# A change to a kernel

A Trainium2 kernel in raw Bass. Each change is traced through the code before it is run; then its result is given, and at the end why.

## The inputs

From the reference program:

~~~python
D_MODEL = 1024
BATCH = 1
SEQ = 256
DEPTH = 1
RET_HEADS = 4
RET_QK_DIM = 128
RET_V_DIM = 256
RET_CHUNK = 128
ROPE_BASE = 10000.0
MOBA_HEADS = 8
MOBA_HEAD_DIM = 128
MOBA_BLOCK = 256
MOBA_TOPK = 3
MOBA_Q_CHUNK = 16
D_FF = 2816
CONV_WIDTH = 3
NORM_EPS = 1e-6
RET_QK = RET_HEADS * RET_QK_DIM
RET_V = RET_HEADS * RET_V_DIM
MOBA_W = MOBA_HEADS * MOBA_HEAD_DIM
IN_SPLITS = (RET_QK, RET_QK, RET_V, RET_V, MOBA_W, MOBA_W, MOBA_W)
D_IN = RET_QK * 2 + RET_V * 2 + MOBA_W * 3
kernel_name = "hybrid_retention_moba_convffn"
_drawn_inputs = setup_inputs
def setup_inputs(seed: int = 0) -> dict:
    key = jax.random.key(seed)
    ks = jax.random.split(key, 18)
    f32 = jnp.float32
    def nrm(k, shape, fan_in):
        return jax.random.normal(k, shape, f32) * (fan_in ** -0.5)
    def gain(k, shape):
        return 1.0 + 0.02 * jax.random.normal(k, shape, f32)
    def small(k, shape):
        return 0.02 * jax.random.normal(k, shape, f32)
    L = DEPTH
    return {
        "x": jax.random.normal(ks[0], (BATCH, SEQ, D_MODEL), f32),
        "attn_norm": gain(ks[1], (L, D_MODEL)),
        "w_in": nrm(ks[2], (L, D_MODEL, D_IN), D_MODEL),
        "ret_norm_gain": gain(ks[3], (L, RET_V)),
        "ret_norm_bias": small(ks[4], (L, RET_V)),
        "moba_q_gain": gain(ks[5], (L, MOBA_HEAD_DIM)),
        "moba_k_gain": gain(ks[6], (L, MOBA_HEAD_DIM)),
        "w_ret_o": nrm(ks[7], (L, RET_V, D_MODEL), RET_V),
        "w_moba_o": nrm(ks[8], (L, MOBA_W, D_MODEL), MOBA_W),
        "w_gate": nrm(ks[9], (L, D_MODEL, 2 * D_MODEL), D_MODEL),
        "b_gate": small(ks[10], (L, 2 * D_MODEL)),
        "w_out": nrm(ks[11], (L, D_MODEL, D_MODEL), D_MODEL),
        "ffn_norm": gain(ks[12], (L, D_MODEL)),
        "w_up": nrm(ks[13], (L, D_MODEL, 2 * D_FF), D_MODEL),
        "conv_w": nrm(ks[14], (L, CONV_WIDTH, 2 * D_FF), CONV_WIDTH),
        "conv_b": small(ks[15], (L, 2 * D_FF)),
        "w_down": nrm(ks[16], (L, D_FF, D_MODEL), D_FF),
    }
def setup_inputs(seed=0):
    import zlib
    import numpy as np
    out = dict(_drawn_inputs(seed))
    spreads = {}
    factors = {'attn_norm': 3.532,
     'ret_norm_gain': 8.0,
     'ret_norm_bias': 8.0,
     'moba_q_gain': 8.0,
     'moba_k_gain': 8.0,
     'b_gate': 8.0,
     'ffn_norm': 12.365,
     'conv_b': 12.013}
    for name, (base, spread) in spreads.items():
        noise = np.random.default_rng([zlib.crc32(name.encode()), seed]).standard_normal(out[name].shape)
        drawn = base * np.exp(spread * noise) if base else spread * noise
        out[name] = __import__('jax').numpy.asarray(drawn.astype(out[name].dtype))
    for name, factor in factors.items():
        out[name] = (out[name] * factor).astype(out[name].dtype)
    return out
~~~

## The kernel

This version passes the check below. Parts that the changes do not touch are left out, as marked.

~~~python
import math
import numpy as np
import concourse.bass as bass
from concourse import mybir
from contextlib import ExitStack
P = 128
SEQ, D = 256, 1024
NT = SEQ // P
KT = D // P
RET_HEADS, RET_QK, RET_V = 4, 128, 256
MOBA_HEADS, HEAD = 8, 128
D_FF = 2816
EPS = 1e-6
BLOCK_COLS = 512
HALF_ELEMS = 2048
SLOTS = 4
SHIFT = 8
# ... lines 18 to 24 stand in the diff
MASKED = -3.0e38
(V_R0, V_R1, Q_R, K_R, G_R0, G_R1, Q_M0, Q_M1, K_M0, K_M1, V_M0, V_M1,
 GATE_R0, GATE_R1, RET_O0, RET_O1, GATE_M0, GATE_M1, MOBA_O0, MOBA_O1,
 OUT0, OUT1, UP0) = range(23)
TOKEN_BLOCKS = (V_R0, V_R1, G_R0, G_R1, Q_M0, Q_M1, K_M0, K_M1, V_M0, V_M1, OUT0, OUT1)
DOWN_FIRST_HALF = 2 * (UP0 + UP_BLOCKS)
OUT_PIECES = ((0, 0, 512), (0, 512, 1024), (1, 0, 512), (1, 512, 768), (1, 768, 1024))
HALVES = DOWN_FIRST_HALF + DOWN_HALVES
UNITS = {}
for _name, _count in (("inv_row", 1), ("ret_scores", 4), ("ret_out", 4), ("scores0", 4), ("scores1", 4),
                      ("moba_out0", 2), ("moba_out1", 2), ("h2_t0", 2), ("h2_t1", 2)):
    UNITS[_name] = (sum(c for _, c in UNITS.values()), _count)
def unit(name, j):
    return UNITS[name][0] + j
COL_Q_GAIN, COL_K_GAIN, COL_RET_GAIN, COL_RET_BIAS, COL_GATE_BIAS, COL_CONV = 0, 1, 2, 10, 18, 34
CONV_COLS = 16 * UP_BLOCKS
COLS = COL_CONV + CONV_COLS
def hybrid_layer(nc, x, x_chan0, x_chan1, x_chan2, x_chan3, weights, gain_row_in, cols, ident_in, mask_in, rotary_in, decay_in, out):
    f32 = mybir.dt.float32
    f32r = mybir.dt.float32r
    u16 = mybir.dt.uint16
    ALU = mybir.AluOpType
    ACT = mybir.ActivationFunctionType
    x_view = x.rearrange("(t p) d -> p t d", p=P)
    out_view = out.rearrange("(t p) d -> p t d", p=P)
    with ExitStack() as ctx:
        def sb(name, shape, dt=f32):
            return ctx.enter_context(nc.sbuf_tensor(name, shape, dt))
        def sem(name):
            return ctx.enter_context(nc.semaphore(name))
        raw = [sb(f"w_raw{r}", [P, HALF_ELEMS]) for r in range(SLOTS)]
        inv_x = sb("inv_x", [P, 2])
        h_hi = sb("h_hi", [P, KT, SEQ], f32r)
        h_lo = sb("h_lo", [P, KT, SEQ], f32r)
        a_hi = sb("a_hi", [P, D_FF // P, SEQ], f32r)
        a_lo = sb("a_lo", [P, D_FF // P, SEQ], f32r)
# ... lines 61 to 78 left out
        x_head = sb("xs", [P, 2 * KT + 2048])
        w_pair = [w_pair0, w_pair1, w_pair2, w_pair3]
        xs, gain_col = x_head[:, 2 * KT:], x_head[:, 0:KT]
# ... lines 82 to 89 left out
        ret_t = area[:, 0:2048].rearrange("p (k s) -> p k s", k=KT)
        gates = area[:, 0:2048].rearrange("p (k s) -> p k s", k=KT)
        qr_t = area[:, 2048:3072].rearrange("p (h s) -> p h s", h=RET_HEADS)
        kr_t = area[:, 3072:4096].rearrange("p (h s) -> p h s", h=RET_HEADS)
        v_r = [part[:, KT:2 * KT, :].rearrange("p (t h) d -> p t h d", t=NT) for part in (a_hi, a_lo)]
# ... lines 95 to 98 left out
        g_t = area[:, 6144:8192].rearrange("p (k s) -> p k s", k=KT)
# ... lines 100 to 103 left out
        u_in = area[:, 0:2 * 4 * (PAD + SEQ)].rearrange("p (b m s) -> p b m s", b=2, m=4)
        conv = area[:, 2064:2064 + 2048].rearrange("p (b m s) -> p b m s", b=2, m=4)
        xg_hi, xg_lo = a_hi[:, 0:KT, :], a_lo[:, 0:KT, :]
        square_out = a_hi[:, 2 * KT:2 * KT + 4, :].rearrange("p k s -> p (k s)")
        square_out2 = a_lo[:, 2 * KT:2 * KT + 4, :].rearrange("p k s -> p (k s)")
        discard = a_hi[:, 2 * KT:2 * KT + 4, :].rearrange("p k (i c) -> p (k i) c", c=P)
        prod = conv[:, :, 2:4, :]
        x_tok = xs[:, :].rearrange("p (t d) -> p t d", t=NT)
        x_t = xs[:, :].rearrange("p (k s) -> p k s", k=KT)
        hn_t = area[:, 2048:4096].rearrange("p (k s) -> p k s", k=KT)
        y_tok = ys[:, :].rearrange("p (t d) -> p t d", t=NT)
        qn = xs[:, :].rearrange("p (b t d) -> p b t d", b=2, t=NT)
        ret_probs = xs[:, 0:1536].rearrange("p (h s) -> p h s", h=4)
        probs = [xs[:, 0:1536].rearrange("p (h s) -> p h s", h=4),
                 ys[:, 0:1536].rearrange("p (h s) -> p h s", h=4)]
        merged = ys[:, :].rearrange("p (k s) -> p k s", k=KT)
        ret_planes = [area[:, 1024 * t:1024 * t + 1024].bitcast(u16) for t in range(NT)]
        ret_turned = [area[:, 2048 + 1024 * t:3072 + 1024 * t].bitcast(u16) for t in range(NT)]
        up_planes = [[part.bitcast(u16) for part in parts]
                     for parts in ([y_tok[:, t, 512:1024] for t in range(NT)],
                                   [area[:, 6160 + 512 * t:6672 + 512 * t] for t in range(NT)])]
        up_turned = [[area[:, 4112 + 1024 * jj + 512 * t:4624 + 1024 * jj + 512 * t].bitcast(u16) for t in range(NT)]
                     for jj in range(2)]
        PAIR = 2 * 3 * P
        pair_planes = [[area[:, 3584:3584 + PAIR], area[:, 5120:5120 + PAIR]], [xs[:, 0:PAIR], area[:, 5120:5120 + PAIR]]]
        pair_turned = [[area[:, 4352:4352 + PAIR], area[:, 2048:2048 + PAIR]],
                       [xs[:, PAIR:2 * PAIR], area[:, 3584:3584 + PAIR]]]
        planes = [part.bitcast(u16).rearrange("p (t w c) -> p t w c", t=NT, w=2)
                  for part in (area[:, 4096:5120], ys[:, 0:1024], area[:, 4096:5120], area[:, 5120:6144])]
        turned = [part.bitcast(u16).rearrange("p (t w h s) -> p t w h s", t=NT, w=2, h=4)
                  for part in (area[:, 5120:6144], ys[:, 1024:2048], ys[:, 0:1024], xs[:, 0:1024])]
        gate_tok = [area[:, 4096 + 1024 * q:5120 + 1024 * q].rearrange("p (t d) -> p t d", t=NT) for q in range(2)]
        gate_planes = [area[:, 6144 + 1024 * q:7168 + 1024 * q].bitcast(u16).rearrange("p (t w c) -> p t w c", t=NT, w=2)
                       for q in range(2)]
        gate_turned = [part.bitcast(u16).rearrange("p (t w m s) -> p t w m s", t=NT, w=2, m=4)
                       for part in (area[:, 2048:3072], xs[:, 1024:2048])]
        JOIN_ORDER = (0, 2, 3, 1)
        bank = [ctx.enter_context(nc.psum_tensor(f"bank{i}", [P, 512], f32)) for i in range(8)]
        raw_loaded = [sem(f"raw_loaded{r}") for r in range(SLOTS)]
        head_loaded = {(n, q): raw_loaded[n] if q == cuts[-2] else sem(f"head_loaded{n}{q}")
                       for n, cuts in enumerate(HEAD_CUTS) for q in cuts[:-1]}
        x_chan_loaded = [sem(f"x_chan_loaded{c}") for c in range(len(X_PIECES))]
        xg_hi_ready = sem("xg_hi_ready")
        xg_lo_ready = sem("xg_lo_ready")
        hn_ready = sem("hn_ready")
        warm_done = sem("warm_done")
        hi_ready = sem("hi_ready")
        lo_ready = sem("lo_ready")
        piece_hi = sem("piece_hi")
        piece_lo = sem("piece_lo")
        half_used = sem("half_used")
        bank_read = [sem(f"bank_read{s}") for s in range(2)]
        unit_made = sem("unit_made")
        unit_read = [sem(f"unit_read{k}") for k in range(4)]
        x_loaded = [sem(f"x_loaded{t}") for t in range(NT)]
        ident_loaded = sem("ident_loaded")
        rotary_loaded = sem("rotary_loaded")
        tables_loaded = sem("tables_loaded")
        x_again = sem("x_again")
        gain2_loaded = sem("gain2_loaded")
        zeros_ready = sem("zeros_ready")
        sums_x = [sem(f"sums_x{t}") for t in range(NT)]
        inv_x_ready = sem("inv_x_ready")
        h_hi_ready = sem("h_hi_ready")
        h_ready = sem("h_ready")
        rot_ready = sem("rot_ready")
        v_hi_ready = sem("v_hi_ready")
        ret_p_hi_ready = sem("ret_p_hi_ready")
        ret_p_split = sem("ret_p_split")
        gn_stats_ready = sem("gn_stats_ready")
        gn_rstd_ready = sem("gn_rstd_ready")
        sums_qk = sem("sums_qk")
        inv_qk_ready = sem("inv_qk_ready")
        ret_affine = sem("ret_affine")
        ret_gated = sem("ret_gated")
        ret_hi_ready = sem("ret_hi_ready")
        ret_split = sem("ret_split")
        neg_max_ready = sem("neg_max_ready")
        exp_done = sem("exp_done")
        probs_ready = sem("probs_ready")
        pair_planes_ready = sem("pair_planes_ready")
# ... lines 185 to 194 left out
        up_summed = sem("up_summed")
        h2_hi_ready = sem("h2_hi_ready")
        pads_ready = sem("pads_ready")
        up_planes_ready = sem("up_planes_ready")
        up_was_turned = [[sem(f"up_was_turned{jj}{t}") for t in range(NT)] for jj in range(2)]
        up_in_ready = sem("up_in_ready")
        up_scaled = sem("up_scaled")
        conv_gate_done = sem("conv_gate_done")
        silu_done = sem("silu_done")
        prod_ready = sem("prod_ready")
        a_hi_ready = sem("a_hi_ready")
        a_split = sem("a_split")
        piece_summed = sem("piece_summed")
        last_columns_added = sem("last_columns_added")
        out_ready = sem("out_ready")
        stored = sem("stored")
        planes_ready = sem("planes_ready")
        heads_turned = [[sem(f"heads_turned{q}{t}") for t in range(NT)] for q in range(4)]
        heads_joined = sem("heads_joined")
        keys_scaled = sem("keys_scaled")
        gate_planes_ready = sem("gate_planes_ready")
        gate_was_turned = [[sem(f"gate_was_turned{q}{t}") for t in range(NT)] for q in range(2)]
        gates_joined = sem("gates_joined")
        ret_planes_ready = sem("ret_planes_ready")
        ret_turned_done = [sem(f"ret_turned_done{t}") for t in range(NT)]
        ret_joined = sem("ret_joined")
        gains_ready = sem("gains_ready")
        dve_step = sem("dve_step")
        pool_step = sem("pool_step")
        def ubank(u):
            return bank[4 + u % 4]
        def wait_unit_read(eng, u):
            eng.wait_ge(unit_read[u % 4], u // 4 + 1)
        def wait_bank_read(eng, b, j):
            eng.wait_ge(bank_read[b % 2], 2 * (b // 2) + j + 1)
        def block_bank(b, j):
            return bank[2 * (b % 2) + j]
        def value_bank(b, t):
            return (bank[6 + t] if b == V_R0 else block_bank(b, t))[:, :]
        def w_parts(n, r=None):
            r = n % SLOTS if r is None else r
            moving = not isinstance(n, int) or n // 2 in TOKEN_BLOCKS or n >= 2 * UP0
            first = SHIFT if moving else 0
            return [w_pair[r][:, first + HALF_ELEMS * i:first + HALF_ELEMS * i + HALF_ELEMS] for i in range(2)]
        block = ctx.enter_context(nc.Block())
        @block.sync
        def _(sp):
            def load_quarters(n, q0):
                q1 = q0 + HEAD_CUTS[n][1]
                part = weights[n, 32 * q0:32 * q1, :].rearrange("g (s c) -> (g s) c", c=512 * (q1 - q0))
# ... lines 245 to 253 stand in the diff
            load_quarters(0, 1)
            load_quarters(1, 1)
            load_x_chan(2, x_chan2)
            for q in (2, 3):
                for n in (0, 1):
                    load_quarters(n, q)
            load_x_chan(3, x_chan3)
            for q in (0, 2):
                for n in (2, 3):
                    load_quarters(n, q)
                if q == 0:
                    for t in range(NT):
                        sp.dma_start(y_tok[:, t, :], x_view[:, t, :]).then_inc(x_loaded[t], 16)
            sp.dma_start(ident[:, :], ident_in).then_inc(ident_loaded, 16)
            for r in range(SLOTS):
                sp.wait_ge(lo_ready, r + 1)
                sp.dma_start(raw[r][:, :], weights[SLOTS + r]).then_inc(raw_loaded[r], 16)
                if r == 0:
                    sp.dma_start(rotary, rotary_in).then_inc(rotary_loaded, 16)
                if r == SLOTS - 1:
                    sp.dma_start(decay, decay_in).then_inc(tables_loaded, 16)
                    sp.dma_start(mask[:, :], mask_in).then_inc(tables_loaded, 16)
                    sp.dma_start(col[:, :], cols).then_inc(tables_loaded, 16)
            def turn_heads(q):
                for t in range(NT):
                    sp.wait_ge(planes_ready, 2 * q + t + 1)
                    if q == 2:
                        sp.wait_ge(heads_turned[1][0], 16)
                        sp.wait_ge(heads_turned[1][1], 16)
                    sp.dma_start(turned[q][:, t].rearrange("p w h s -> p (w h) s"),
                                 planes[q][:, t].rearrange("p w c -> p (w c)"), transpose=True)\
                        .then_inc(heads_turned[q][t], 16)
            def turn_pairs(g):
                for j in range(2):
                    sp.wait_ge(pair_planes_ready, 2 * g + j + 1)
                    if g:
                        sp.wait_ge(pair_was_turned[0][0], 16)
                    sp.dma_start(pair_turned[g][j].bitcast(u16).rearrange("p (b s) -> p b s", s=P),
                                 pair_planes[g][j].bitcast(u16), transpose=True).then_inc(pair_was_turned[g][j], 16)
            LAST_TURN = 2 * GATE_R1 + 9
            def turn_gates(q):
                for t in range(NT):
                    sp.wait_ge(gate_planes_ready, 2 * q + t + 1)
                    sp.dma_start(gate_turned[q][:, t].rearrange("p w m s -> p (w m) s"),
                                 gate_planes[q][:, t].rearrange("p w c -> p (w c)"), transpose=True)\
                        .then_inc(gate_was_turned[q][t], 16)
            def turn_ret(t):
                sp.wait_ge(ret_planes_ready, t + 1)
                for c in range(2):
                    sp.dma_start(ret_turned[t][:, 1024 * c:1024 * c + 1024].rearrange("p (b s) -> p b s", s=P),
# ... lines 304 to 309 left out
            for n in range(2 * SLOTS, LAST_TURN + 1):
                sp.wait_ge(lo_ready, n - SLOTS + 1)
                sp.dma_start(raw[n % SLOTS][:, :], weights[n]).then_inc(raw_loaded[n % SLOTS], 16)
# ... lines 313 to 320 left out
            def load_rounds(first, end):
                with sp.Fori(first, end) as i:
                    for r in range(SLOTS):
                        sp.wait_ge(lo_ready, i * SLOTS + (r + 1))
                        sp.dma_start(raw[r][:, :], weights[i * SLOTS + (r + SLOTS)]).then_inc(raw_loaded[r], 16)
            def turn_up(b, t):
                sp.wait_ge(up_planes_ready, 2 * b + t + 1)
                if b >= 2:
                    sp.wait_ge(up_in_ready, 2 * (b - 2) + t + 1)
                sp.dma_start(up_turned[b % 2][t].rearrange("p (b s) -> p b s", s=P), up_planes[b % 2][t], transpose=True)\
# ... lines 331 to 333 left out
            for n in range(UP_LOADS, HALVES):
                sp.wait_ge(lo_ready, n - SLOTS + 1)
                sp.dma_start(raw[n % SLOTS][:, :], weights[n]).then_inc(raw_loaded[n % SLOTS], 16)
# ... lines 337 to 339 left out
            for q, (t, c0, c1) in enumerate(OUT_PIECES):
                sp.wait_ge(out_ready, q + 1)
                sp.dma_start(out_view[:, t, c0:c1], y_tok[:, t, c0:c1]).then_inc(stored, 16)
            sp.wait_ge(stored, 16 * len(OUT_PIECES))
        @block.gpsimd
        def _(pool):
# ... lines 346 to 350 left out
            def inv_sqrt(dst, src, factor, width):
                step(nc.gpsimd.tensor_scalar(dst, src, factor, EPS, ALU.mult, ALU.add))
# ... lines 353 to 384 left out
            for q in range(4):
# ... lines 386 to 390 left out
                if q == 0:
                    pool.wait_ge(tables_loaded, 48)
                    nc.gpsimd.tensor_tensor(col[:, COL_K_GAIN:COL_K_GAIN + 1], col[:, COL_K_GAIN:COL_K_GAIN + 1],
                                            col[:, COL_Q_GAIN:COL_Q_GAIN + 1], ALU.mult).then_inc(gains_ready, 1)
# ... lines 395 to 409 left out
            for t in range(NT):
                pool.wait_ge(sums_x2, 2 * t + 1)
                step(nc.gpsimd.tensor_scalar(inv_x2[:, t:t + 1], ss_x2[:, 2 * t:2 * t + 1], 1.0 / D, EPS,
                                             ALU.mult, ALU.add))
                pool.wait_ge(sums_x2, 2 * t + 2)
                step(nc.gpsimd.tensor_scalar(inv_x2[:, t:t + 1], ss_x2[:, 2 * t + 1:2 * t + 2], 1.0 / D,
                                             inv_x2[:, t:t + 1], ALU.mult, ALU.add))
                nc.gpsimd.tensor_tensor(inv_x2[:, t:t + 1], inv_x2[:, t:t + 1], neg_half[:, 0:1], ALU.pow)\
                    .then_inc(inv_x2_ready, 1)
            for b in range(UP_BLOCKS):
                for t in range(NT):
                    wait_bank_read(pool, UP0 + b, t)
                    if b >= 2:
                        pool.wait_ge(up_was_turned[b % 2][t], 16 * (b // 2))
                    nc.gpsimd.tensor_copy(up_planes[b % 2][t].rearrange("p (w c) -> p w c", w=2),
                                          y_tok[:, t, 0:512].bitcast(u16).rearrange("p (c w) -> p w c", w=2))\
                        .then_inc(up_planes_ready, 1)
        @block.tensor
        def _(pe):
            mm = nc.tensor.matmul
            def wait_bank_free(b):
                if b > Q_R:
                    wait_bank_read(pe, b - 2, 1)
            def start_unit(name, j):
                u = unit(name, j)
                if u >= 4:
                    wait_unit_read(pe, u - 4)
                return ubank(u)
            def token_half(out_banks, n, tiles, first, last):
                hi, lo = (w.rearrange("p (k c) -> p k c", k=4) for w in w_parts(n))
                for kk, t in [(kk, t) for kk in range(4) for t in range(NT)]:
                    k = tiles[kk]
                    s_hi, s_lo = (part[:, k, P * t:P * t + P] for part in (h_hi, h_lo))
                    o = out_banks[t][:, :]
                    mm(o, s_hi, hi[:, kk, :], start=(first and kk == 0), stop=False)
                    mm(o, s_hi, lo[:, kk, :], start=False, stop=False)
                    ins = mm(o, s_lo, hi[:, kk, :], start=False, stop=(last and kk == 3))
                return ins
            def value_products(k):
                for b in (V_R0, V_R1):
                    n, kk = 2 * (k // 4) + b, k % 4
                    hi, lo = (w[:, 512 * kk:512 * kk + 512] for w in w_parts(n))
                    if b == V_R0:
                        pe.wait_ge(xg_hi_ready, k + 1)
                    pe.wait_ge(piece_hi, 2 * k + b + 1)
                    for t in range(NT):
                        mm(value_bank(b, t), xg_hi[:, k, P * t:P * t + P], hi, start=(k == 0), stop=False)
                    if b == V_R0:
                        pe.wait_ge(xg_lo_ready, k + 1)
                    for t in range(NT):
                        mm(value_bank(b, t), xg_lo[:, k, P * t:P * t + P], hi, start=False, stop=False)
                    if kk < 3:
                        pe.wait_ge(piece_lo, 2 * (3 * (k // 4) + kk) + b + 1)
                    else:
                        pe.wait_ge(lo_ready, n + 1)
                    for t in range(NT):
                        ins = mm(value_bank(b, t), xg_hi[:, k, P * t:P * t + P], lo, start=False, stop=(k == KT - 1))
                    if kk == 3:
                        ins.then_inc(half_used, 1)
            def token_block(b):
                for h in range(2):
                    n = 2 * b + h
                    pe.wait_ge(lo_ready, n + 1)
                    if b == G_R0:
                        pe.wait_ge(h_ready, h + 1)
                    if h == 0:
                        wait_bank_free(b)
                    token_half([block_bank(b, t) for t in range(NT)], n, range(4 * h, 4 * h + 4), h == 0, h == 1)\
                        .then_inc(half_used, 1)
            def channel_half(banks, n, slot, r_hi, r_lo, h):
                hi, lo = (w.rearrange("p (k c) -> p k c", k=4) for w in w_parts(n, slot))
                for m in range(4):
                    o = banks[m // 2][:, SEQ * (m % 2):SEQ * (m % 2) + SEQ]
                    for kk in range(4):
                        k = 4 * h + kk
                        s_hi, s_lo = hi[:, kk, P * m:P * m + P], lo[:, kk, P * m:P * m + P]
                        mm(o, s_hi, r_hi[:, k, :], start=(k == 0 and m % 2 == 0), stop=False)
                        mm(o, s_hi, r_lo[:, k, :], start=False, stop=False)
                        ins = mm(o, s_lo, r_hi[:, k, :], start=False, stop=(k == KT - 1 and m % 2 == 1))
                return ins
            def channel_block(b, r_hi, r_lo, between=None):
# ... lines 491 to 499 left out
            def transposes(name, j, pieces):
                o = start_unit(name, j)
                for c, piece in enumerate(pieces):
                    ins = nc.tensor.transpose(o[:, P * c:P * c + P], piece, ident[:, :])
# ... lines 504 to 511 left out
            keep_warm(WARM_UP).then_inc(warm_done, 1)
# ... lines 513 to 520 left out
            def tail_ret_scores():
                for h in range(RET_HEADS):
# ... lines 523 to 526 left out
                    mm(o[:, 0:SEQ], kr_t[:, h, 0:P], qr_t[:, h, :], start=True, stop=False)
                    mm(o[:, SEQ:SEQ + P], kr_t[:, h, P:SEQ], qr_t[:, h, P:SEQ], start=False, stop=True)\
# ... lines 529 to 545 left out
            def tail_scores(g):
                for j in range(4):
# ... lines 548 to 553 left out
                    mm(o[:, P:P + SEQ], qm_t[:, h, P:SEQ], km_t[:, h, :], start=False, stop=True)\
                        .then_inc(unit_made, 1)
            def tail_moba_out(g):
# ... lines 557 to 560 left out
                for j in range(2):
                    o = start_unit(f"moba_out{g}", j)
                    for i in range(2):
                        h = 4 * g + 2 * j + i
                        v0, v1 = (v_m[:, g, t, HEAD * (h % 4):HEAD * (h % 4) + HEAD] for t in range(NT))
                        mm(o[:, SEQ * i:SEQ * i + SEQ], v0, probs_t[:, h, 0:SEQ], start=(i == 0), stop=False)
                        ins = mm(o[:, SEQ * i + P:SEQ * i + SEQ], v1, probs_t[:, h, SEQ:SEQ + P],
                                 start=False, stop=(i == 1))
                    ins.then_inc(unit_made, 1)
            for k in range(KT):
# ... lines 571 to 573 left out
            channel_block(Q_R, xg_hi, xg_lo)
            channel_block(K_R, xg_hi, xg_lo)
# ... lines 576 to 595 left out
            channel_block(MOBA_O0, a_hi[:, KT:2 * KT], a_lo[:, KT:2 * KT])
            channel_block(MOBA_O1, a_hi[:, KT:2 * KT], a_lo[:, KT:2 * KT])
# ... lines 598 to 640 left out
            def up_tile(n, slot, jj, free, t, h):
# ... lines 642 to 647 left out
                for kk in range(4):
# ... lines 649 to 652 left out
                    ins = mm(o, s_lo, hi[:, kk, :], start=False, stop=(k == KT - 1))
# ... lines 654 to 660 left out
                    read_first = UP0 - 2 if jj else UP0
                    for t in range(NT):
                        for h in range(2):
                            up_tile(i * 4 + (first + h), (first + h) % SLOTS, jj, i * 2 + (read_first + t + 1), t, h)
            for j in range(DOWN_HALVES):
                n = DOWN_FIRST_HALF + j
                pe.wait_ge(lo_ready, n + 1)
                pe.wait_ge(a_split, j + 1)
                hi, lo = (w.rearrange("p (k n c) -> p k n c", k=2, n=2) for w in w_parts(n))
                last = j == DOWN_HALVES - 1
                if last:
                    for t, first, end in OUT_PIECES:
                        c, c0 = divmod(first, 512)
                        c1 = c0 + end - first
                        alone = end - first < 512
                        if alone:
                            pe.wait_ge(bank_read[0], UP0 + UP_BLOCKS + 1)
                        o = bank[c0 // 256][:, 0:256] if alone else bank[4 + 2 * t + c][:, c0:c1]
                        for kk in range(2):
                            s_hi, s_lo = (a[:, 2 * j + kk, P * t:P * t + P] for a in (a_hi, a_lo))
                            mm(o, s_hi, hi[:, kk, c, c0:c1], start=(alone and kk == 0), stop=False)
                            mm(o, s_hi, lo[:, kk, c, c0:c1], start=False, stop=False)
                            ins = mm(o, s_lo, hi[:, kk, c, c0:c1], start=False, stop=(kk == 1))
                        ins.then_inc(piece_summed, 1)
                    break
                for kk, t in [(kk, t) for kk in range(2) for t in range(NT)]:
                    k = 2 * j + kk
                    s_hi, s_lo = (a[:, k, P * t:P * t + P] for a in (a_hi, a_lo))
                    for c in range(2):
                        mm(bank[4 + 2 * t + c][:, :], s_hi, hi[:, kk, c, :], start=(k == 0), stop=False)
                        mm(bank[4 + 2 * t + c][:, :], s_hi, lo[:, kk, c, :], start=False, stop=False)
                    for c in range(2):
                        ins = mm(bank[4 + 2 * t + c][:, :], s_lo, hi[:, kk, c, :], start=False,
                                 stop=(c == 1 and t == 1 and kk == 1 and j == DOWN_HALVES - 2))
                ins.then_inc(half_used, 1)
# ... lines 696 to 701 stand in the diff
                act.wait_ge(raw_loaded[r], 16 * (n // SLOTS + 1) if count is None else count)
                if not isinstance(n, int) or n >= SLOTS:
                    act.wait_ge(half_used, n - (SLOTS - 1))
                A(w_parts(n, r)[0], raw[r][:, :], ACT.Copy).then_inc(hi_ready, 1)
            def split_quarter(n, q):
                if (n, q) in head_loaded:
                    act.wait_ge(head_loaded[n, q], 16)
                c = slice(512 * q, 512 * q + 512)
                A(w_parts(n)[0][:, c], raw[n][:, c], ACT.Copy).then_inc(piece_hi, 1)
# ... lines 711 to 719 stand in the diff
                        for t, scratch in enumerate((square_out, square_out2)):
                            act.wait_ge(x_loaded[t], 16)
                            A(scratch, y_tok[:, t, :], ACT.Square, accum_out=ss_x[:, t:t + 1]).then_inc(sums_x[t], 1)
            def copy_block(b, dst):
                for t in range(NT):
                    act.wait_ge(half_used, 2 * b + 2)
                    A(dst(t), block_bank(b, t)[:, :], ACT.Copy).then_inc(bank_read[b % 2], 1)
            def ret_values_high(b):
                for t in range(NT):
                    act.wait_ge(half_used, b + 3)
                    act.wait_ge(inv_x_ready, t + 1)
                    h = 2 * (b - V_R0)
                    A(v_r[0][:, t, h:h + 2, :], value_bank(b, t).rearrange("p (h d) -> p h d", h=2), ACT.Identity,
                      scale=inv_x[:, t:t + 1]).then_inc(v_hi_ready, 1)
            def ret_probs_high():
                for h in range(RET_HEADS):
                    wait_unit_read(act, unit("ret_scores", h))
                    A(ret_p[0][:, h, :], ret_probs[:, h, :], ACT.Copy).then_inc(ret_p_hi_ready, 1)
            def h_high():
                for kh in range(2):
                    k = slice(4 * kh, 4 * kh + 4)
                    if kh == 0:
                        act.wait_ge(hn_ready, 1)
                    else:
                        wait_unit_read(act, unit("inv_row", 0))
                    A(h_hi[:, k, :], hn_t[:, k, :], ACT.Copy).then_inc(h_hi_ready, 1)
            def join_words(dst, turned):
                return A(dst.bitcast(u16).rearrange("p h (s w) -> p w h s", w=2), turned, ACT.Copy)
            def scale_keys(g):
                act.wait_ge(gains_ready, 1)
                for t in range(NT):
                    act.wait_ge(heads_joined, 2 * JOIN_ORDER.index(2 + g) + t + 1)
                    part = km_t[:, 4 * g:4 * g + 4, P * t:P * t + P]
                    A(part, part, ACT.Identity, scale=col[:, COL_K_GAIN:COL_K_GAIN + 1]).then_inc(keys_scaled, 1)
            def silu_gates(b):
# ... lines 755 to 766 left out
            def sigmoid_gates(b, first, bias):
                act.wait_ge(half_used, 2 * b + 2)
                for j in range(2):
                    if first == GATE_M0:
                        wait_bank_read(act, RET_O1, 1)
                    for i in range(2):
                        k = 4 * (b - first) + 2 * j + i
                        c = COL_GATE_BIAS + bias + k
                        ins = A(gates[:, k, :], block_bank(b, j)[:, SEQ * i:SEQ * i + SEQ], ACT.Sigmoid,
# ... lines 776 to 783 left out
            def ret_scale():
                act.wait_ge(ret_joined, NT)
                for k in range(KT):
# ... lines 787 to 795 left out
            def exps(g):
                act.wait_ge(neg_max_ready, g + 1)
                for j in range(4):
                    for c, (lo_c, hi_c) in enumerate(((0, P), (P, P + SEQ))):
# ... lines 800 to 803 left out
            def attn_read(g):
                for j in range(2):
                    u = unit(f"moba_out{g}", j)
                    k = KT + 4 * g + 2 * j
# ... lines 808 to 833 left out
            first = {
# ... lines 835 to 843 left out
                GATE_M0: lambda: (attn_read(1), sigmoid_gates(GATE_M0, GATE_M0, KT)),
                GATE_M1: lambda: sigmoid_gates(GATE_M1, GATE_M0, KT),
# ... lines 846 to 885 left out
            def up_scale(b):
# ... lines 887 to 889 left out
                for j in range(2):
                    for m in (2 * j, 2 * j + 1):
                        c = COL_CONV + 16 * b + 4 * m
                        ins = A(conv[:, b % 2, m, :], u_in[:, b % 2, m, PAD:PAD + SEQ], ACT.Identity,
# ... lines 894 to 903 left out
                n = 2 * (UP0 + b) + 4
                split(n)
                if b < UP_BLOCKS:
                    up_tok_read(b, 1)
                split(n + 1)
                if b >= 2:
                    up_high(b - 2)
                if b >= 1:
                    up_join(b - 1)
                    up_scale(b - 1)
                if b + 1 < UP_BLOCKS:
                    up_tok_read(b + 1, 0)
                if b >= 1:
                    up_silu(b - 1)
            up_high(UP_BLOCKS - 1)
            for n in range(DOWN_FIRST_HALF + 6, HALVES):
                split(n)
        @block.vector
        def _(dve):
            tt = nc.vector.tensor_tensor
            ts = nc.vector.tensor_scalar
            stt = nc.vector.scalar_tensor_tensor
            done = [0]
            def step(ins):
                done[0] += 1
                ins.then_inc(dve_step, 1)
                dve.wait_ge(dve_step, done[0])
            def split(n, r=None):
                r = n % SLOTS if r is None else r
                dve.wait_ge(hi_ready, n - 3)
                hi, lo = w_parts(n, r)
                tt(lo, raw[r][:, :], hi.bitcast(f32), ALU.subtract).then_inc(lo_ready, 1)
            def split_quarter(n, q):
                dve.wait_ge(piece_hi, 2 * (4 * (n // 2) + q) + n % 2 + 1)
                c = slice(512 * q, 512 * q + 512)
# ... lines 939 to 944 stand in the diff
                    op0=ALU.mult, op1=ALU.subtract).then_inc(xg_lo_ready, 1)
            def scale_tables():
                u = unit("inv_row", 0)
                dve.wait_ge(unit_made, u + 1)
                dve.wait_ge(rotary_loaded, 16)
                for table in (cos_t, sin_t):
                    ins = tt(table, table, ubank(u)[:, 0:SEQ], ALU.mult)
                step(ins)
            def normalise():
                u = unit("inv_row", 0)
                for k in range(KT):
                    ins = stt(out=hn_t[:, k, :], in0=x_t[:, k, :], scalar=gain_col[:, k:k + 1], in1=ubank(u)[:, 0:SEQ],
                              op0=ALU.mult, op1=ALU.mult)
                    if k == 3:
                        ins.then_inc(hn_ready, 1)
                ins.then_inc(unit_read[u % 4], 1)
            def h_low():
                for kh in range(2):
                    k = slice(4 * kh, 4 * kh + 4)
                    dve.wait_ge(h_hi_ready, kh + 1)
                    tt(h_lo[:, k, :], hn_t[:, k, :], h_hi[:, k, :].bitcast(f32), ALU.subtract).then_inc(h_ready, 1)
# ... lines 966 to 971 stand in the diff
                        if (k, b) == (4, V_R1):
                            dve.wait_ge(warm_done, 1)
                        split_quarter(2 * (k // 4) + b, k % 4)
            def rotated(b):
                return (qr_t if b == Q_R else kr_t)
            def sine_parts(j):
                return ys[:, 512 * j:512 * j + 512].rearrange("p (h s) -> p h s", h=2)
            def rotate(b):
                dve.wait_ge(half_used, 2 * b + 2)
                half = RET_QK // 2
                def spread(table, a, z):
                    return table[a:z, :].unsqueeze(1).broadcast_to([z - a, 2, SEQ])
                for j in range(2):
                    ps = block_bank(b, j)[:, :].rearrange("p (h s) -> p h s", h=2)
                    tmp = sine_parts(j)
                    tt(rotated(b)[:, 2 * j:2 * j + 2, :], ps, spread(cos_t, 0, P), ALU.mult)
                    tt(tmp[0:half], ps[half:P], spread(sin_t, half, P), ALU.mult)
                    tt(tmp[half:P], ps[0:half], spread(sin_t, 0, half), ALU.mult).then_inc(bank_read[b % 2], 1)
            def rotate_sums(b):
                for j in range(2):
                    wait_bank_read(dve, b, j)
                    dst = rotated(b)[:, 2 * j:2 * j + 2, :]
                    tt(dst, dst, sine_parts(j), ALU.add).then_inc(rot_ready, 1)
                dve.wait_ge(rot_ready, 2 * (b - Q_R) + 2)
            def decays():
                dve.wait_ge(tables_loaded, 48)
                for h in range(RET_HEADS):
                    u = unit("ret_scores", h)
                    dve.wait_ge(unit_made, u + 1)
                    tt(ret_probs[:, h, :], ubank(u)[:, 0:3 * P], decay[:, 3 * P * h:3 * P * h + 3 * P], ALU.mult)\
                        .then_inc(unit_read[u % 4], 1)
            def ret_probs_low():
                for h in range(RET_HEADS):
                    dve.wait_ge(ret_p_hi_ready, h + 1)
                    tt(ret_p[1][:, h, :], ret_probs[:, h, :], ret_p[0][:, h, :].bitcast(f32), ALU.subtract)\
                        .then_inc(ret_p_split, 1)
            def ret_values_low(b):
                for t in range(NT):
                    dve.wait_ge(v_hi_ready, 2 * (b - V_R0) + t + 1)
                    h = 2 * (b - V_R0)
                    stt(out=v_r[1][:, t, h:h + 2, :], in0=value_bank(b, t).rearrange("p (h d) -> p h d", h=2),
                        scalar=inv_x[:, t:t + 1], in1=v_r[0][:, t, h:h + 2, :].bitcast(f32),
                        op0=ALU.mult, op1=ALU.subtract).then_inc(bank_read[b % 2], 1)
# ... lines 1015 to 1025 left out
            def group_norm():
                dve.wait_ge(gn_rstd_ready, 1)
                for h in range(RET_HEADS):
                    u = unit("ret_out", h)
                    for t in range(NT):
                        i = 2 * h + t
                        ins = ts(y_tok[:, t, RET_V * h:RET_V * h + RET_V], ubank(u)[:, RET_V * t:RET_V * t + RET_V],
                                 gn_mv[:, i, 0:1], gn_rstd[:, i:i + 1], ALU.subtract, ALU.mult)
                    ins.then_inc(unit_read[u % 4], 1)
            def qk_norm(b):
# ... lines 1036 to 1039 left out
                for t in range(NT):
                    tt(qn[:, q % 2, t].rearrange("p (h d) -> p h d", h=4),
                       block_bank(b, t)[:, :].rearrange("p (h d) -> p h d", h=4),
                       inv_qk[:, q, 4 * t:4 * t + 4].unsqueeze(2).broadcast_to([P, 4, HEAD]), ALU.mult)\
# ... lines 1044 to 1062 left out
            def ret_gate(g):
                dve.wait_ge(gates_joined, 4)
                for j in range(2 * g, 2 * g + 2):
                    dve.wait_ge(ret_affine, j + 1)
                    k = slice(2 * j, 2 * j + 2)
                    tt(ret_t[:, k, :], ret_t[:, k, :], g_t[:, k, :], ALU.mult).then_inc(ret_gated, 1)
# ... lines 1069 to 1073 left out
            def masked_max(g):
# ... lines 1075 to 1077 left out
                for j in range(4):
                    u = unit(f"scores{g}", j)
                    dve.wait_ge(unit_made, u + 1)
                    for c, (lo_c, hi_c) in enumerate(((0, P), (P, P + SEQ))):
# ... lines 1082 to 1088 left out
                ts(neg_max[:, 8 * g:8 * g + 8], row_max[:, 8 * g:8 * g + 8], -QK_SCALE, None, ALU.mult)\
                    .then_inc(neg_max_ready, 1)
            def normalise_probs(g):
                dve.wait_ge(exp_done, g + 1)
                step(nc.vector.reciprocal(inv_sum[:, 8 * g:8 * g + 8], row_sum[:, 8 * g:8 * g + 8]))
                for j in range(4):
                    for c, (lo_c, hi_c) in enumerate(((0, P), (P, P + SEQ))):
                        i = 8 * g + 2 * j + c
                        ins = ts(probs[g][:, j, lo_c:hi_c], probs[g][:, j, lo_c:hi_c], inv_sum[:, i:i + 1], None,
                                 ALU.mult)
# ... lines 1099 to 1109 left out
            def attn_low(g):
                for j in range(2):
                    u = unit(f"moba_out{g}", j)
                    k = slice(KT + 4 * g + 2 * j, KT + 4 * g + 2 * j + 2)
# ... lines 1114 to 1116 left out
            def gate_ret(b):
# ... lines 1118 to 1122 left out
                for j in range(2):
                    k = slice(4 * (b - RET_O0) + 2 * j, 4 * (b - RET_O0) + 2 * j + 2)
                    tt(merged[:, k, :], block_bank(b, j)[:, :].rearrange("p (m s) -> p m s", m=2), gates[:, k, :],
                       ALU.mult).then_inc(bank_read[b % 2], 1)
                wait_bank_read(dve, b, 1)
            def gate_moba(b):
# ... lines 1129 to 1135 left out
                def gated(j):
                    i, k = parts(j)
                    tt(gates[:, k, :], block_bank(b, j)[:, :].rearrange("p (m s) -> p m s", m=2), gates[:, k, :],
                       ALU.mult).then_inc(bank_read[b % 2], 1)
# ... lines 1140 to 1163 left out
            def normalise2(t):
# ... lines 1165 to 1167 left out
                for c in range(2):
                    stt(out=y_tok[:, t, 512 * c:512 * c + 512], in0=x_tok[:, t, 512 * c:512 * c + 512],
                        scalar=inv_x2[:, t:t + 1], in1=gain_row[:, 512 * c:512 * c + 512],
                        op0=ALU.mult, op1=ALU.mult).then_inc(xn2_ready, 1)
# ... lines 1172 to 1232 left out
            def up_conv(b):
                jj = b % 2
                for j in range(2):
                    dve.wait_ge(up_scaled, 2 * b + j + 1)
                    for tap in (1, 0):
                        for i in range(2):
                            m = 2 * j + i
                            c = COL_CONV + 16 * b + 4 * m + tap
                            ins = stt(out=conv[:, jj, m, :], in0=u_in[:, jj, m, tap:tap + SEQ],
                                      scalar=col[:, c:c + 1], in1=conv[:, jj, m, :], op0=ALU.mult, op1=ALU.add)
# ... lines 1243 to 1248 left out
                tt(prod[:, jj, :, :], conv[:, jj, 0:2, :], prod[:, jj, :, :], ALU.mult).then_inc(prod_ready, 1)
# ... lines 1250 to 1297 left out
def _tables():
    half = RET_QK // 2
    inv_freq = np.power(np.float32(10000.0), -np.arange(half, dtype=np.float32) / np.float32(half))
    ang = (np.arange(SEQ, dtype=np.float32)[:, None] * inv_freq[None, :].astype(np.float32)).astype(np.float64)
    cos, sin = np.cos(ang).T, np.sin(ang).T
    rotary = np.concatenate([np.concatenate([cos, cos]), np.concatenate([sin, -sin])], 1).astype(np.float32)
    key, query = np.arange(P)[:, None], np.arange(SEQ)[None, :]
    decay = np.zeros((P, RET_HEADS, 3 * P))
    for h in range(RET_HEADS):
        d = np.where(query >= key, np.exp(np.log1p(-2.0 ** (-5.0 - h)) * np.maximum(query - key, 0)), 0.0)
        decay[:, h, 0:SEQ] = d
        decay[:, h, SEQ:] = d[:, 0:P]
# ... lines 1310 to 1313 left out
def kernel(x, attn_norm, w_in, ret_norm_gain, ret_norm_bias, moba_q_gain, moba_k_gain, w_ret_o, w_moba_o,
# ... lines 1315 to 1321 left out
    x_chan = a["x"][0].T.reshape(KT, P, SEQ).transpose(1, 0, 2).reshape(P, KT * SEQ)
    arrays = {
        "x": a["x"][0],
        "x_chan0": np.concatenate([_columns(a["attn_norm"][0]), np.zeros((P, KT), np.float32), x_chan[:, 0:SEQ]], 1),
        **{f"x_chan{c}": x_chan[:, SEQ * k0:SEQ * k1] for c, (k0, k1) in enumerate(X_PIECES) if c},
# ... lines 1327 to 1338 left out
    out = nc.dram_tensor("out_dram", (SEQ, D), mybir.dt.float32, kind="ExternalOutput").ap()
    hybrid_layer(nc, *args, out)
    r = run_bass_kernel_spmd(nc, [arrays], core_ids=[0])
    return r.results[0]["out_dram"].reshape(1, SEQ, D)
~~~

## The check

Each version is built for the chip and then run in the instruction-level simulator with its race detector on. The run must end, and the outputs must be finite and agree with the reference within bounds. A version can fail by a data race, a semaphore race, a deadlock, NaN or inf, wrong values, a read of memory that it has not written, or a refusal by the build. The simulator fills memory that was never written with NaN and refuses most reads of bytes that still belong to an earlier tile. The race detector takes semaphore waits and drains, with what follows from them, as order. Queue order serves between TensorE's matmuls and transposes, except in the row-tile case below; on another engine it does not order a compute instruction's write after an earlier compute instruction's read, whatever the distance. It also counts as data races, when nothing orders them, two engines on one PSUM bank and 32-partition quadrant, reads included; two matmuls from different row tiles of one tiling mode into one bank and quadrant; and two Pool instructions in which different Q7 cores both read or both write the same 16 partitions, the cores being counted from each operand's start partition. A wait on an engine's compute instruction covers its earlier compute instructions. Most reads of SBUF or PSUM bytes last written under another tensor's name are refused, padding included.

## Change 1, to the kernel above

~~~diff
--- before.py
+++ after.py
@@ -18,7 +18,7 @@
 UP_COLS = 256
 UP_BLOCKS = D_FF // UP_COLS
 DOWN_HALVES = D_FF // P // 2
-WARM_UP = 7
+WARM_UP = 6
 X_PIECES = ((0, 1), (1, 2), (2, 4), (4, 8))
 HEAD_CUTS = ((0, 1, 2, 3, 4), (0, 1, 2, 3, 4), (0, 2, 4), (0, 2, 4))
 QK_SCALE = 1.0 / math.sqrt(HEAD)
@@ -245,9 +245,7 @@
                 sp.dma_start(raw[n][:, 512 * q0:512 * q1], part).then_inc(head_loaded[n, q0], 16)
             def load_x_chan(c, piece):
                 k0, k1 = X_PIECES[c]
-                a, z = 2 * KT + SEQ * k0 if k0 else 0, 2 * KT + SEQ * k1
-                sp.dma_start(x_head[:, a:z], piece).then_inc(x_chan_loaded[c], 16)
-            load_x_chan(0, x_chan0)
+                sp.dma_start(x_head[:, 2 * KT + SEQ * k0:2 * KT + SEQ * k1], piece).then_inc(x_chan_loaded[c], 16)
             load_quarters(0, 0)
             load_quarters(1, 0)
             load_x_chan(1, x_chan1)
@@ -696,6 +694,7 @@
         @block.scalar
         def _(act):
             A = nc.scalar.activation
+            act.dma_start(x_head[:, 0:2 * KT + SEQ], x_chan0).then_inc(x_chan_loaded[0], 16)
             nc.scalar.preload_act_table(ACT.Square)
             def split(n, r=None, count=None):
                 r = n % SLOTS if r is None else r
@@ -711,9 +710,12 @@
             def xg_high(k):
                 A(xg_hi[:, k, :], x_t[:, k, :], ACT.Identity, scale=gain_col[:, k:k + 1]).then_inc(xg_hi_ready, 1)
             for c, (k0, k1) in enumerate(X_PIECES):
-                act.wait_ge(x_chan_loaded[c], 16)
+                if c:
+                    act.wait_ge(x_chan_loaded[0], 16)
+                    act.wait_ge(x_chan_loaded[c], 16)
                 for k in range(k0, k1):
-                    xg_high(k)
+                    if k:
+                        xg_high(k)
                     for b in (V_R0, V_R1):
                         split_quarter(2 * (k // 4) + b, k % 4)
                     if k == 5:
@@ -939,6 +941,8 @@
                 hi, lo = w_parts(n)
                 tt(lo[:, c], raw[n][:, c], hi[:, c].bitcast(f32), ALU.subtract)\
                     .then_inc(piece_lo if q < 3 else lo_ready, 1)
+            def xg_high_first():
+                ts(xg_hi[:, 0, :], x_t[:, 0, :], gain_col[:, 0:1], None, ALU.mult).then_inc(xg_hi_ready, 1)
             def xg_low(k):
                 dve.wait_ge(xg_hi_ready, k + 1)
                 stt(out=xg_lo[:, k, :], in0=x_t[:, k, :], scalar=gain_col[:, k:k + 1], in1=xg_hi[:, k, :].bitcast(f32),
@@ -966,6 +970,8 @@
                 dve.wait_ge(h_ready, 2)
             for c, (k0, k1) in enumerate(X_PIECES):
                 dve.wait_ge(x_chan_loaded[c], 16)
+                if c == 0:
+                    xg_high_first()
                 for k in range(k0, k1):
                     xg_low(k)
                     for b in (V_R0, V_R1):
~~~

### Trace

1. The hunks in order.
 - `WARM_UP` goes from 7 to 6; it sizes `keep_warm(WARM_UP)`, which increments `warm_done`.
 - `load_x_chan` loses its special case for k0 = 0, and the sync queue's `load_x_chan(0, x_chan0)` is removed.
 - The scalar queue gains a DMA of `x_chan0` into `x_head[:, 0:2 * KT + SEQ]`, semaphore `x_chan_loaded[0]`.
 - The scalar loop no longer waits on piece 0 at c = 0, waits on pieces 0 and c for c >= 1, and skips `xg_high(0)`.
 - VectorE gains `xg_high_first`, a `ts` writing `xg_hi[:, 0, :]` and incrementing `xg_hi_ready`.
 - The vector loop calls it at c == 0, after the wait on `x_chan_loaded[0]`.

2. Warm-up count. `keep_warm(WARM_UP).then_inc(warm_done, 1)` still increments once, on the last instruction it returns. The consumer is `dve.wait_ge(warm_done, 1)` at (4, V_R1), so the threshold does not depend on the count. The body of `keep_warm` is left out; six instead of seven changes only how many warm matmuls precede.

3. DMA ranges. KT = 8, so 2 * KT = 16.
 - Old piece 0: a = 0, z = 16 + 256 = 272. New: `x_head[:, 0:272]`. The source is 8 + 8 + 256 = 272 columns, as `arrays["x_chan0"]` shows.
 - Piece 1: 272 to 528. Piece 2: 528 to 1040. Piece 3: 1040 to 2064. Both formulas agree for k0 > 0.
 - 2 * KT + 2048 = 2064 is the width of `x_head`, so all of it is written.
 The DMA from ACT is a plain fp32 copy, and ACT is an HWDGE issuer, so it is legal. It counts 16 on a dedicated semaphore, and both waiters ask for 16.

4. Does anything on ACT read the first piece before it has landed? At c = 0 the loop runs only `split_quarter(0, 0)` and `split_quarter(1, 0)`. Each waits on its `head_loaded` entry and reads `raw[n]`, writing `w_pair`. Neither touches `x_head`. From c = 1 on, `xg_high(k)` reads `gain_col[:, k:k + 1]`, in columns 0 to 7 of piece 0. The added `act.wait_ge(x_chan_loaded[0], 16)` covers it. `preload_act_table` reads no data. Nothing is read unwritten.

5. The new `ts` operand rules. `xg_hi[:, 0, :]` is an SBUF view of `a_hi`, f32r, [128, 256]. Input `x_t[:, 0, :]` is SBUF fp32 of the same shape; the scalar is a [P, 1] fp32 pointer operand. VectorE already writes f32r in `xg_low` with the same inputs. One op with `None` second scalar also appears in `normalise_probs`. The value is x times gain, rounded to f32r by the output, and `xg_low` subtracts that stored value, so the hi/lo sum holds. No shape or value fault appears.

6. Next, who increments `xg_hi_ready`, and in what order? Before the change all eight increments came from ACT, in k order, so value k + 1 meant plane k was written. Now:
 - VectorE: k = 0, once.
 - ACT: k = 1 to 7, seven times.
 Consumers: `pe.wait_ge(xg_hi_ready, k + 1)` in `value_products`, and `dve.wait_ge(xg_hi_ready, k + 1)` in `xg_low`.
 For threshold 1 to mean plane 0, VectorE's increment must precede ACT's first.

7. Is ACT held behind VectorE by anything? ACT's run up to its first increment is:
 - DMA issue, table preload;
 - `split_quarter(0, 0)`, waits `head_loaded[0, 0]`, increments `piece_hi` to 1;
 - `split_quarter(1, 0)`, waits `head_loaded[1, 0]`, `piece_hi` to 2;
 - waits `x_chan_loaded[0]` >= 16 and `x_chan_loaded[1]` >= 16;
 - `xg_high(1)`, increments `xg_hi_ready`.
 Every wait is on a DMA semaphore. None is on `piece_lo`, `xg_lo_ready`, `lo_ready` or any other VectorE product. So ACT's k = 1 increment and VectorE's k = 0 increment are unordered.

8. Could VectorE be ordered first through the DMA waits? VectorE waits `x_chan_loaded[0]` >= 16, then runs `xg_high_first`. ACT waits on that same semaphore, so both start from a common event with no edge between them. Piece 1 is issued by sync without any wait on VectorE. In time, VectorE probably finishes first, because ACT still has two 512-column copies and another DMA to await. That is timing, not a semaphore edge, and between two engines the detector takes only waits and drains, with what follows from them, as order.

9. First trip of the consumers. PE, k = 0, b = V_R0: `pe.wait_ge(xg_hi_ready, 1)`, then `piece_hi` >= 1, then a matmul with stationary `xg_hi[:, 0, 0:128]`. The value 1 can come from ACT's k = 1 with plane 0 still unwritten. `pe.wait_ge(piece_hi, 1)` is ACT's own work and gives no VectorE edge.
 VectorE, k = 0: `dve.wait_ge(xg_hi_ready, 1)` follows `xg_high_first` in program order, but the same threshold can be met by ACT. The following `stt` reads `xg_hi[:, 0, :]`; the VectorE page says its drain does not make a same-engine read-after-write safe without a semaphore. So this wait is also ambiguous.

10. Middle trip, k = 3: the threshold is 4. ACT's k = 1, 2, 3, 4 could supply 4 without VectorE. Last trip, k = 7: threshold 8 needs all seven from ACT and the one from VectorE, so it is exact. The total still reaches 8, so nothing hangs.
 PE's later `pe.wait_ge(xg_lo_ready, 1)` is ordered after VectorE's k = 0 stages, but it comes after the first matmuls on plane 0.

11. Remaining places. ACT's c loop still visits every (k, b), so `piece_hi` counts are unchanged. VectorE's `split_quarter` thresholds stay the same. The Square scratches at k == 5 use planes 16 to 19 of `a_hi` and of `a_lo`, away from `xg_hi` and `xg_lo` planes 0 to 7. No circular wait arises: `xg_high_first` depends only on the ACT DMA, issued first on ACT.

12. Weighing. DMA, shapes, values and liveness all hold. The fault is the shared `xg_hi_ready`: two engines' unordered increments can each satisfy the threshold-1 wait on PE and VectorE. It rests on missing order and exists on every schedule the detector analyses. The underlying pair, VectorE's write of plane 0 against PE's read, could be reported as a data race, but that follows from the ambiguous wait, which is met first. The forecast is a semaphore race on `xg_hi_ready`, with a data race on `xg_hi[:, 0, :]` as the alternative label.

Verdict before the run: it fails with a semaphore race (chance of passing: 5 in 100).

### Result

The version failed with a semaphore race.

~~~text
SemaphoreRace: Activation (I-2811) increments semaphore 116:xg_hi_ready from 1 to 2 and is not ordered after DVE (I-3482)'s wait for it >= 1, which can be met by DVE (I-3480) (incremented it to 1) and also by this update: on hardware the wait may pass after either.
~~~

## Trying a fix

Steps 6 to 9 found it. I-3480 is VectorE's increment of `xg_hi_ready` to 1, I-3482 the wait in `xg_low(0)`, I-2811 ACT's in `xg_high(1)`. ACT's increment must follow VectorE's: a wait on ACT supplies that and keeps every threshold k + 1.

~~~diff
--- before.py
+++ after.py
@@ -713,4 +713,6 @@
                 if c:
                     act.wait_ge(x_chan_loaded[0], 16)
+                    if c == 1:
+                        act.wait_ge(xg_hi_ready, 1)
                     act.wait_ge(x_chan_loaded[c], 16)
                 for k in range(k0, k1):
~~~

ACT's seven increments now all come after VectorE's, so count k + 1 again means planes 0 to k, for PE and VectorE alike. An increment ordered after those a wait counted is safe. The total stays 8. `xg_high_first` needs only the DMA that ACT issues first, so no cycle appears. The remaining risk is a fault hidden behind the first, such as a left-out line that depends on the old order. Chance of passing: 90 in 100.

The patched version passed the check.

The run confirms that the one added wait is enough; the patched version was not run on a chip. It cures the fault: ScalarE's first increment of `xg_hi_ready` now follows VectorE's. It gives up the overlap of `xg_high(1)` with `xg_high_first`, an order that planes 0 and 1 do not need for their data. No part of the change is taken back, and the code shows no other place to mend.

## Why change 1 failed

The rule behind the message is this: with increments of 1, as here, an increment that a wait does not count must be ordered after that wait, or after those increments that the wait counted and that the waiter does not already know of; otherwise the wait may be met by either. Before the change ScalarE made all eight increments in k order, so each count named the planes written.

A chip is exposed too: if ScalarE came first, TensorE's `pe.wait_ge(xg_hi_ready, 1)` could pass with plane 0 unwritten, and VectorE's `stt` could read it stale, since the Trainium skill's VectorE page says DRAIN does not make a same-engine read-after-write safe. That order was not run.

The trace in hindsight. Steps 6 and 7 decided it. The result bears out step 9 on VectorE's own wait, which the message names by id; the same ambiguity on TensorE is not named.

Step 10 is false for TensorE in "ACT's k = 1, 2, 3, 4 could supply 4 without VectorE". Before its k = 3 wait, TensorE has passed `pe.wait_ge(xg_lo_ready, k + 1)` for k = 0, 1 and 2, taking the products in k order as the loop over `KT` likely does, so `xg_lo_ready` is at least 3. VectorE issues those `xg_low` instructions after `xg_high_first`, whose increment is therefore among the 4, with 3 from ScalarE.

The data race on plane 0 offered in step 12 shares this cause, and none was reported for the patched version. Step 2's view of `keep_warm` rested on a left-out body.

To carry over. When one write of a counted series moves to another engine, check for each wait on the shared semaphore that every increment it does not count is ordered after that wait, or after the increments that it counts. If one is ordered after neither, the count alone may no longer say which writes were made.
